# A change to a kernel

A Trainium2 kernel in Tile. Each change is traced through the code before it is run; then its result is given, and at the end why.

## The inputs

From the reference program:

~~~python
D_MODEL = 1024
BATCH = 1
SEQ = 512
DEPTH = 1
DEC_BATCH = 8
DEC_SEQ = 4
PAST_LEN = 2048
PAGE_SIZE = 128
MIX_WIDTH = D_MODEL
HEAD_DIM = 64
N_ATT_HEADS = (MIX_WIDTH // 2) // HEAD_DIM
ATT_WIDTH = N_ATT_HEADS * HEAD_DIM
N_ML_HEADS = 4
ML_WIDTH = MIX_WIDTH - ATT_WIDTH
ML_DK = ML_WIDTH // N_ML_HEADS
ML_DV = ML_DK
DILATED_PATTERNS = ((128, 1), (512, 4), (2048, 16))
MAX_WINDOW = 2048
ROPE_THETA = 10000.0
D_FF = 256 * ((8 * D_MODEL // 3 + 255) // 256)
ML_CHUNK = 128
NORM_EPS = 1e-6
IN_WIDTH = 3 * ATT_WIDTH + 4 * ML_WIDTH + 2 * N_ML_HEADS
kernel_name = "hymba_dilated_swa_mlstm_macaron_step"
_drawn_inputs = setup_inputs
def setup_inputs(seed: int = 0) -> dict:
    key = jax.random.key(seed)
    ks = jax.random.split(key, 24)
    f32 = jnp.float32
    def nrm(k, shape, scale):
        return jax.random.normal(k, shape, f32) * scale
    def gain(k, shape):
        return 1.0 + 0.02 * jax.random.normal(k, shape, f32)
    win_buf = min(MAX_WINDOW, PAST_LEN)
    return {
        'x_prompt': nrm(ks[0], (BATCH, SEQ, D_MODEL), 1.0),
        'x_sample': nrm(ks[1], (DEC_BATCH, DEC_SEQ, D_MODEL), 1.0),
        'cache_k_win': nrm(ks[2], (DEPTH, DEC_BATCH, win_buf, N_ATT_HEADS, HEAD_DIM), 1.0),
        'cache_v_win': nrm(ks[3], (DEPTH, DEC_BATCH, win_buf, N_ATT_HEADS, HEAD_DIM), 1.0),
        'state_C': nrm(ks[4], (DEPTH, DEC_BATCH, N_ML_HEADS, ML_DK, ML_DV), 0.3),
        'state_n': nrm(ks[5], (DEPTH, DEC_BATCH, N_ML_HEADS, ML_DK), 0.3),
        'state_m': jax.random.uniform(ks[6], (DEPTH, DEC_BATCH, N_ML_HEADS), f32, 0.0, 4.0),
        'ffn1_norm': gain(ks[7], (DEPTH, D_MODEL)),
        'ffn1_w_gate': nrm(ks[8], (DEPTH, D_MODEL, D_FF), D_MODEL ** -0.5),
        'ffn1_w_up': nrm(ks[9], (DEPTH, D_MODEL, D_FF), D_MODEL ** -0.5),
        'ffn1_w_down': nrm(ks[10], (DEPTH, D_FF, D_MODEL), D_FF ** -0.5),
        'mix_norm': gain(ks[11], (DEPTH, D_MODEL)),
        'w_in': nrm(ks[12], (DEPTH, D_MODEL, IN_WIDTH), D_MODEL ** -0.5),
        'q_norm': gain(ks[13], (DEPTH, HEAD_DIM)),
        'k_norm': gain(ks[14], (DEPTH, HEAD_DIM)),
        'b_igate': nrm(ks[15], (DEPTH, N_ML_HEADS), 0.1),
        'b_fgate': jnp.linspace(3.0, 6.0, N_ML_HEADS, dtype=f32)[None, :] + nrm(ks[16], (DEPTH, N_ML_HEADS), 0.1),
        'ml_out_norm': gain(ks[17], (DEPTH, N_ML_HEADS, ML_DV)),
        'w_out': nrm(ks[18], (DEPTH, MIX_WIDTH, D_MODEL), MIX_WIDTH ** -0.5),
        'ffn2_norm': gain(ks[19], (DEPTH, D_MODEL)),
        'ffn2_w_gate': nrm(ks[20], (DEPTH, D_MODEL, D_FF), D_MODEL ** -0.5),
        'ffn2_w_up': nrm(ks[21], (DEPTH, D_MODEL, D_FF), D_MODEL ** -0.5),
        'ffn2_w_down': nrm(ks[22], (DEPTH, D_FF, D_MODEL), D_FF ** -0.5),
    }
def setup_inputs(seed=0):
    import zlib
    import numpy as np
    out = dict(_drawn_inputs(seed))
    spreads = {}
    factors = {'ffn1_norm': 3.079,
     'q_norm': 26.935,
     'k_norm': 8.515,
     'b_igate': 8.0,
     'ml_out_norm': 25.181,
     'ffn2_norm': 7.66}
    for name, (base, spread) in spreads.items():
        noise = np.random.default_rng([zlib.crc32(name.encode()), seed]).standard_normal(out[name].shape)
        drawn = base * np.exp(spread * noise) if base else spread * noise
        out[name] = __import__('jax').numpy.asarray(drawn.astype(out[name].dtype))
    for name, factor in factors.items():
        out[name] = (out[name] * factor).astype(out[name].dtype)
    return out
~~~

## The kernel

This version passes the check below. Parts that the changes do not touch are left out, as marked.

~~~python
from collections import deque
from contextlib import ExitStack
import concourse.bass as bass
import concourse.tile as tile
from concourse import mybir
from concourse._compat import with_exitstack
F32 = mybir.dt.float32
F32R = mybir.dt.float32r
AF = mybir.ActivationFunctionType
OP = mybir.AluOpType
AX = mybir.AxisListType
PSUM = bass.MemoryType.PSUM
DRAM = bass.MemoryType.DRAM
P = 128
D = 1024
S = 512
B = 8
T = 4
NS = B * T
N = S + NS
HN = N // 2
KD = D // P
# ... lines 23 to 26 left out
PAST = 2048
# ... lines 28 to 33 left out
CH = S // P
FAR = 6
NK = P + T
G = B * NH
V1 = P + 1
HB = B // 2
KS = float(P) ** -0.5
NT2 = 61
SCORE_AHEAD = 1.5
SCORE_PRIO = 1
# ... lines 44 to 51 stand in the diff
        self.threads = []
        self.free = {"mm": [0.0] * 2, "aux": [0.0] * 4}
        self.port = deque(maxlen=8)
    def spawn(self, gen, prio=5, at=0.0, aux=0, cond=None):
        self.threads.append([prio, len(self.threads), at, aux, cond, gen])
        self.threads.sort(key=lambda h: h[0])
    def avail(self, kind, n):
        return n <= len(self.free[kind])
    def take(self, kind, n):
        self.free[kind].sort()
        for _ in range(n):
            self.t = max(self.t, self.free[kind].pop(0))
    def done(self, *tiles, kind="aux"):
        for p in tiles:
            self.free[kind].append(self.used[p.tensor.name][0] + 0.2)
    def runnable(self, h):
        if h[2] > self.t or (h[4] is not None and not h[4]()):
# ... lines 69 to 79 left out
    def poll(self):
        again = True
        while again:
            again = False
            for h in list(self.threads):
                if h in self.threads and self.runnable(h):
                    self.resume(h)
                    again = True
                    break
# ... lines 89 to 95 stand in the diff
            self.poll()
            if not cond():
                self.idle()
    def finish(self):
        self.poll()
        while self.threads:
            self.idle()
    def tensor_engine(self, at, cost):
        while self.busy and self.busy[0][1] < at - 3.4:
            self.busy.popleft()
        load = sum(b - max(a, at - 3.4) for a, b in self.busy)
        if load < 1.0:
            self.warm = False
        elif load > 3.0:
            self.warm = True
        end = at + cost * (1 if self.warm else 2)
        if self.busy and at - self.busy[-1][1] < 0.02:
            self.busy[-1][1] = end
        else:
            self.busy.append([at, end])
        return end, end
    def R(self, *aps):
        return max(self.ready.get(a.tensor.name, (0.0, ""))[0] for a in aps) + 0.2
    def U(self, *aps):
        return max(self.used.get(a.tensor.name, (0.0, ""))[0] for a in aps) + 0.2
    def after(self, seen, aps, eng):
        t = 0.0
        for a in aps:
            end, by = seen.get(a.tensor.name, (0.0, eng))
            if by == eng == "dma" and seen is self.used:
# ... lines 126 to 128 left out
    def issue(self, eng, cost, outs, ins, port=False):
        at = max(self.after(self.ready, ins, eng), self.after(self.used, outs, eng))
        if eng == "pe":
            self.t, end = self.tensor_engine(max(self.t, at), cost)
        elif eng == "dma":
            self.clock["hw"] = max(self.clock["hw"], at, self.t) + (0.65 if size(outs[0]) < 1024 else 0.47)
            end = self.clock[eng] = max(self.clock[eng], self.clock["hw"] + 0.65) + cost
            end += 0.77
        else:
            at = max(self.clock[eng], at, self.t)
            if port and eng == "dve":
                for a, b in self.port:
                    at = b if a <= at < b else at
            end = self.clock[eng] = at + cost
            if port and eng == "pool":
                self.port.append((at, end))
        for a in outs:
            self.ready[a.tensor.name] = (end, eng)
        for a in list(ins) + list(outs):
            if end >= self.used.get(a.tensor.name, (0.0, ""))[0]:
                self.used[a.tensor.name] = (end, eng)
def size(ap):
    n = 1
    for x in ap.shape[1:]:
        n *= x
    return n
class Engine:
    def __init__(self, order, name, raw):
        self.order, self.name, self.raw = order, name, raw
    def cost(self, op, out, ins, kw):
        n = max([size(out)] + [size(a) for a in ins])
# ... lines 160 to 166 stand in the diff
            if func in TABLES and TABLES[func] != self.order.table:
                self.order.table = TABLES[func]
                extra = 1.3
            extra += 0.19 if "accum_out" in kw else 0.0
            return extra + (0.18 if op == "copy" else 0.26) + n * 0.75e-3
        if self.name == "pool":
            return 0.1 + n * (2.3e-3 if op == "tensor_tensor" else 1.0e-3 if op == "memset" else 3.4e-3)
        if op == "reciprocal":
# ... lines 175 to 180 left out
    def __getattr__(self, op):
        fn = getattr(self.raw, op)
        def call(*args, **kw):
            if op == "activation":
                func = args[2]
                if TABLES.get(func) == 1 and self.order.table != 1:
                    self.raw.preload_act_table_set("natural_log_exp_and_others")
# ... lines 188 to 191 left out
            outs = [kw[k] for k in ("out", "accum_out") if k in kw]
            if "out" not in kw:
                outs.append(aps.pop(0))
            ins = aps + [v for k, v in kw.items() if isinstance(v, bass.AP) and k not in ("out", "accum_out")]
            c = self.cost(op, kw.get("out", args[0] if args else None), ins, kw)
            if op == "dma_start" and self.name == "pool":
                self.order.issue("pool", 1.0, [], ins)
                self.order.issue("dma", 0.1, outs, ins)
            else:
                port = op != "memset" and (len(ins) > 1 or op in ("tensor_scalar", "tensor_copy")) and all(
                    a.space == bass.MemoryType.SB for a in ins)
                self.order.issue(self.name, c, outs, ins, port)
# ... lines 204 to 206 left out
def hybrid_layer_kernel(ctx: ExitStack, tc: tile.TileContext, I: dict, C: dict, O: list):
    nc = tc.nc
    (y_prompt, y_sample, k_win_p, v_win_p, k_new_s, v_new_s, C_p, n_p, m_p, C_s, n_s, m_s) = O
    I = {k: (v[0] if v.shape[0] == 1 else v) for k, v in I.items()}
    gp = ctx.enter_context(tc.tile_pool(name="glob", bufs=1))
    wp = ctx.enter_context(tc.tile_pool(name="weights", bufs=1))
    pmm = ctx.enter_context(tc.tile_pool(name="pmm", bufs=2, space=PSUM))
    pax = ctx.enter_context(tc.tile_pool(name="pax", bufs=4, space=PSUM))
    dram = ctx.enter_context(tc.tile_pool(name="scratch", bufs=1, space=DRAM))
    ctx.enter_context(tc.manual_schedule())
    od = Order()
    act, dve, pool = Engine(od, "act", nc.scalar), Engine(od, "dve", nc.vector), Engine(od, "pool", nc.gpsimd)
    dma = Engine(od, "dma", nc.sync)
    dma2 = pool
    R, U, done = od.R, od.U, od.done
    def halves(ap):
        return ap.rearrange("p (a b) -> p a b", a=2)
    def aux():
        return pax.tile([P, 512], F32, name="aux", tag="aux")
    def bc(ap, axis, n):
        a = ap.unsqueeze(axis)
        shape = list(a.shape)
        shape[axis] = n
        return a.broadcast_to(shape)
    def t2(name, shape=(P, N), dt=F32):
        return gp.tile(list(shape), dt, name=name, tag="t2", bufs=NT2)
    def small(name, shape, bufs=1):
        return gp.tile(list(shape), F32, name=name, tag=name, bufs=bufs)
    def mm(out, lhsT, rhs, start=True, stop=True, beside=False, **kw):
        nc.tensor.matmul(out, lhsT, rhs, start=start, stop=stop, **kw)
        n = size(rhs)
        od.issue("pe", 0.05 if beside else n / (2180.0 if rhs.dtype == F32R else 595.0), [out], [lhsT, rhs])
    def tr(out, in_, idn):
        nc.tensor.transpose(out, in_, idn)
        od.issue("pe", 0.107, [out], [in_])
    def copy(out, in_):
# ... lines 243 to 255 stand in the diff
    dve.memset(epsc, EPS)
    xT = [None] * KD
    class Norm:
        def __init__(self, g0):
            self.g0 = g0
            self.x = [None] * KD
            self.begun = self.n = 0
            self.rows = False
            self.rb = None
        def add(self, m):
            x = xT[m]
            yield R(x) - 0.3
            g = gcol[:, self.g0 + m:self.g0 + m + 1]
            xh, xl = t2("xh", dt=F32R), t2("xl", dt=F32R)
            first = self.begun == 0
            self.begun += 1
            act.activation(xh, x, AF.Copy, scale=g)
            if self.rows:
                yield R(xh) - 0.3
                dve.scalar_tensor_tensor(xl, x, g, xh.bitcast(F32), op0=OP.mult, op1=OP.subtract)
                self.x[m] = (xh, xl)
                return
            sq = t2("sq")
            act.activation(sq, x, AF.Square)
            yield R(xh) - 0.3
            dve.scalar_tensor_tensor(xl, x, g, xh.bitcast(F32), op0=OP.mult, op1=OP.subtract)
            self.x[m] = (xh, xl)
            if first:
                self.acc = sq
            else:
                yield R(sq) - 0.3
                dve.tensor_tensor(self.acc, self.acc, sq, op=OP.add)
            self.n += 1
            if self.n == KD:
                od.spawn(self.finish(), 1, R(self.acc) - 0.2, 2)
        def finish(self):
            ms = aux(), aux()
            y, t = t2("rb"), t2("nt")
            for h in range(2):
                h_ = slice(h * HN, (h + 1) * HN)
                mm(ms[h][:, :HN], onesd, self.acc[:, h_])
                act.activation(t[:, h_], ms[h][:, :HN], AF.Ln, bias=epsc)
                act.activation(y[:, h_], t[:, h_], AF.Exp, scale=-0.5)
                act.activation(t[:, h_], y[:, h_], AF.Square)
            for h in range(2):
                h_ = slice(h * HN, (h + 1) * HN)
                dve.scalar_tensor_tensor(t[:, h_], ms[h][:, :HN], EPS, t[:, h_], op0=OP.add, op1=OP.mult)
                dve.tensor_scalar(t[:, h_], t[:, h_], -0.5, 1.5, op0=OP.mult, op1=OP.add)
                dve.tensor_tensor(y[:, h_], y[:, h_], t[:, h_], op=OP.mult)
            done(*ms)
            self.rb = y
            yield 0.0
        def xs(self, k):
            return self.x[k]
    class FastNorm(Norm):
# ... lines 311 to 336 stand in the diff
            for b in range(CH):
                dve.tensor_scalar(dg[:, b * P:(b + 1) * P], ident, y[:, b:b + 1], float(D), op0=OP.mult, op1=OP.mult)
            dve.tensor_scalar(ds, ident[0:NS, 0:NS], y[0:NS, CH:CH + 1], float(D), op0=OP.mult, op1=OP.mult)
            yield R(dg, ds) - 0.2, 2
            pa, pb_ = aux(), aux()
            for b in range(CH):
                mm(pa[:, b * P:(b + 1) * P], onesd, dg[:, b * P:(b + 1) * P])
            mm(pb_[:, 0:NS], onesd[0:NS], ds)
            r = t2("rb")
            copy(r[:, 0:S], pa)
            copy(r[:, S:N], pb_[:, 0:NS])
            done(pa, pb_)
            self.rb = r
            od.spawn(self.operands(), 2, R(r) - 0.2, 0, lambda: self.x[KD - 1] is not None)
        def finish(self):
            yield from super().finish()
            od.spawn(self.operands(), 2, R(self.rb) - 0.2)
        def half(self, h, j):
            o = t2("xn", (P, 2, HN))
            h_ = slice(h * HN, (h + 1) * HN)
            for i in range(2):
                m = 2 * j + i
                dve.scalar_tensor_tensor(o[:, i], xT[m][:, h_], gcol[:, self.g0 + m:self.g0 + m + 1], self.rb[:, h_],
                                         op0=OP.mult, op1=OP.mult)
            return o
        def split(self, name, j, t):
            hi, lo = t2("oh", (P, 2, HN), F32R), t2("ol", (P, 2, HN), F32R)
            yield R(t) - 0.3
            act.copy(hi, t)
            yield R(hi) - 0.3
            dve.tensor_tensor(lo, t, hi.bitcast(F32), op=OP.subtract)
            self.ops[(name, j)] = (hi, lo)
        def operands(self):
            left = [self.half(0, j) for j in range(2)]
            for j in range(2):
                yield from self.split("b11", j, left[j])
            right = [self.half(1, j) for j in range(2)]
            ts = []
            for j in range(2):
                t = t2("xd", (P, 2, HN))
                dve.tensor_tensor(t, right[j], left[j], op=OP.subtract)
                yield from self.split("t1", j, t)
                ts.append(t)
            low = []
            for j in range(2):
                low.append(self.half(1, 2 + j))
                dve.tensor_tensor(ts[j], low[j], ts[j], op=OP.subtract)
# ... lines 384 to 386 left out
            for j in range(2):
                dve.tensor_tensor(right[j], low[j], right[j], op=OP.subtract)
                yield from self.split("t3", j, right[j])
            left = []
            for j in range(2):
                left.append(self.half(0, 2 + j))
                yield from self.split("b21", j, left[j])
            for j in range(2):
                dve.tensor_tensor(ts[j], left[j], ts[j], op=OP.subtract)
                yield from self.split("t4", j, ts[j])
        def op(self, name, k):
            o = self.ops.get((name, k // 2))
            return o and (o[0][:, k % 2], o[1][:, k % 2])
    x_d = dram.tile([KD, P, N], F32, name="x_d")
    def spill():
        yield 0, 0, lambda: n2.n == KD
        for m in range(KD):
            yield R(xT[m]) - 0.3
            dma.dma_start(x_d[m], xT[m])
            xT[m] = None
            yield od.t + 1.0
    def reload():
        yield 0, 0, lambda: at[0] >= first_out - 1
        for m in range(KD):
            x = t2("x")
            dma.dma_start(x, x_d[m])
            xT[m] = x
            yield od.t + 1.0
    def rsqrt(y, v, t):
        act.activation(t, v, AF.Ln)
        act.activation(y, t, AF.Exp, scale=-0.5)
        act.activation(t, y, AF.Square)
        yield R(t) - 0.3
        dve.tensor_tensor(t, t, v, op=OP.mult)
        dve.tensor_scalar(t, t, -0.5, 1.5, op0=OP.mult, op1=OP.add)
        dve.tensor_tensor(y, y, t, op=OP.mult)
    class Raw:
        def __init__(self, w, r0, nk, cols, *more):
            self.w, self.cols = w, cols
            self.parts = [(r0, nk)] + list(more)
# ... lines 427 to 439 stand in the diff
                    dma.dma_start(self.t[:, k0:k0 + nk, :n * P], rows[:, c0:c0 + n * P].rearrange("(k p) c -> p k c", p=P))
                else:
                    for i, c in enumerate(self.cols):
# ... lines 443 to 467 stand in the diff
            self.left, self.t = 1, None
        def load(self):
            self.t = wp.tile([P, 8, 256], F32, name="wraw", tag="wraw", bufs=3)
            for i, w in enumerate(self.ws):
                rows = w[self.r0:self.r0 + 4 * P, self.c0:self.c0 + 2 * P]
                dma.dma_start(self.t[:, 4 * i:4 * i + 4], rows.rearrange("(k p) c -> p k c", p=P))
    class Fast:
        steps = (("b11", "a"), ("t1", "c"), ("t2", "a"), ("b22", "c"), ("t3", "a"), ("b21", "b"), ("t4", "a"))
# ... lines 476 to 478 left out
        def split(self, n):
            def wtile(name, dt):
                return wp.tile([P, 8, P], dt, name=name, tag="wsp", bufs=8)
# ... lines 482 to 486 left out
            if n == 0:
                src = a11
            elif n == 1:
                src = self.s = wtile("ws", F32)
                dve.tensor_tensor(src, a21, a22, op=OP.add)
            elif n == 2:
                src = self.s
                dve.tensor_tensor(src, src, a11, op=OP.subtract)
            elif n == 3:
                src = self.s
                dve.tensor_tensor(src, a12, src, op=OP.subtract)
            elif n == 4:
                src = a21
                dve.tensor_tensor(src, a11, src, op=OP.subtract)
            else:
                src = a12 if n == 5 else a22
            yield R(src) - 0.3
            hi, lo = wtile("whi", F32R), wtile("wlo", F32R)
            act.copy(hi, src)
            yield R(hi) - 0.3
            dve.tensor_tensor(lo, src, hi.bitcast(F32), op=OP.subtract)
            if n == 4:
                self.top.left = 0
            if n == 6:
                self.low.left = 0
            self.w[n] = (hi, lo)
    at, unit, used = [0], [0], [0]
    def run(jobs):
        raws = []
        pos, n = [], 0
        for j in jobs:
            for r in (j.top, j.low) if isinstance(j, Fast) else (j.raw,):
                if r and r not in raws:
                    raws.append(r)
            pos.append(n)
            n += 7 if isinstance(j, Fast) else 2
        def loader():
            for n, r in enumerate(raws):
                if n >= 3:
                    old = raws[n - 3]
                    yield 0, 0, lambda: old.left == 0
                    yield U(old.t)
                if r.t is None:
                    r.load()
            yield 0
        def splitter():
            for n, j in enumerate(jobs):
                if isinstance(j, Fast):
                    for s in range(7):
                        raw = j.low if s else j.top
                        yield 0, 0, lambda: unit[0] >= pos[n] + s - (3 if s == 1 else 2) and raw.t is not None
                        yield from j.split(s)
# ... lines 539 to 544 stand in the diff
        od.spawn(loader(), 0)
        od.spawn(splitter(), 1)
        od.poll()
        def slot():
            od.need(lambda: od.avail("mm", 1))
            od.take("mm", 1)
            ps = pmm.tile([P, 2, 512], F32, name="mm", tag="mm")
# ... lines 552 to 560 stand in the diff
                    for h in hs:
                        mm(ps[:, h, :HN], w[:, k, :], x[:, h * HN:(h + 1) * HN],
                           start=j.start and k == 0 and a == 0, stop=j.stop and k == j.nk - 1 and a == 2)
                od.poll()
        def finish(j, ps):
            if j.stop:
                od.spawn(j.after(ps[:, :, :HN], ps), 0)
                od.poll()
        kept = [None]
        def fast(j, more):
            bank = {"a": kept[0] or slot()}
            for n, (name, b) in enumerate(j.steps):
                unit[0] += n > 0
                od.need(lambda: j.w[n] is not None)
                hi, lo = j.w[n]
                if n == 1:
                    od.need(lambda: sum(f <= od.t for f in od.free["aux"]) >= 2)
# ... lines 578 to 581 left out
                for i in range(2):
                    ps = bank[b][i] if b == "c" else bank[b][:, i]
                    for k in range(4):
                        od.need(lambda: j.op(name, k) is not None)
                        xh, xl = j.op(name, k)
                        for a, (w, x) in enumerate(((hi, xh), (hi, xl), (lo, xh))):
                            mm(ps[:, :HN], w[:, 4 * i + k, :], x, start=n in (0, 1, 5) and k == 0 and a == 0,
                               stop=k == 3 and a == 2, skip_group_check=True)
                        od.poll()
                od.spawn(j.post(n, bank, more), 0)
# ... lines 592 to 606 stand in the diff
                fast(j, isinstance(jobs[i + 3], Fast))
                continue
            if j.start:
                ps = slot()
            if j is jobs[-1]:
                for h in range(2):
                    products(j, ps, range(j.nk), (h,))
                    od.spawn(last_half(h, ps[:, h, :HN]), 0)
                    od.poll()
                continue
            products(j, ps, range(j.nk))
            finish(j, ps)
    def ffn_jobs(pre, get_norm, after):
        wg, wu, wd = I[pre + "_w_gate"], I[pre + "_w_up"], I[pre + "_w_down"]
        jobs = []
        for f0, f1 in zip(PARTS, PARTS[1:]):
# ... lines 623 to 625 left out
            def gate(f, zg=zg):
                def post(ps, full):
                    z = t2("zg")
                    yield 0, 0, lambda: get_norm().rb is not None
                    dve.tensor_tensor(halves(z), ps, halves(get_norm().rb), op=OP.mult)
                    done(full, kind="mm")
                    yield R(z) - 0.5
                    act.activation(z, z, AF.Silu)
                    zg[f] = z
                return post
            def hidden(f, z, hs=hs):
                yield R(z) - 0.3
                hh, hl = t2("hh", dt=F32R), t2("hl", dt=F32R)
                act.copy(hh, z)
                yield R(hh) - 0.3
                dve.tensor_tensor(hl, z, hh.bitcast(F32), op=OP.subtract)
                hs[f] = (hh, hl)
            def up(f, zg=zg, hidden=hidden):
                def post(ps, full):
                    z = t2("zu")
                    yield 0, 0, lambda: zg[f] is not None
                    dve.tensor_tensor(halves(z), ps, halves(get_norm().rb), op=OP.mult)
                    done(full, kind="mm")
# ... lines 649 to 652 left out
            def both(f, hidden=hidden):
                q, h, left = {}, [None, None], [2, 2]
# ... lines 655 to 667 left out
                def post(n, bank, more):
# ... lines 669 to 672 left out
                    elif n == 1:
                        t = keep("p5")
                        for i in range(2):
                            yield R(c[i]) - 0.3
                            act.copy(t[:, i], c[i][:, :HN])
                    elif n == 2:
                        yield R(a) - 0.3
                        act.copy(keep("p6"), a[:, :, :HN])
# ... lines 681 to 694 left out
                    elif n == 5:
# ... lines 696 to 699 left out
                        if not more:
                            done(b, kind="mm")
                        yield R(z) - 0.3
                        yield from gated(0, 0, z)
                    else:
# ... lines 705 to 707 left out
                        done(a, kind="mm")
                return post
            xs = lambda k: get_norm().x[k]
            op = lambda name, k: get_norm().op(name, k)
            for f in range(0, nf, 2):
                c0 = (f0 + f) * P
                if f0 + f >= PLAIN:
                    jobs.append(Fast(Halves((wg, wu), 0, c0), Halves((wg, wu), 4 * P, c0), op, both(f)))
                    continue
                cols = [c0, c0 + P]
                ru = Raw(wu, 0, 8, cols)
                if jobs or f0 or f:
# ... lines 720 to 726 stand in the diff
                    dve.scalar_tensor_tensor(halves(xT[m]), ps, 0.5, halves(xT[m]), op0=OP.mult, op1=OP.add)
                    done(full, kind="mm")
                    if last:
                        yield from after(m)
                    yield 0
                return post
            for m in range(0, KD, 2):
                r = Raw(wd, f0 * P, nf, [m * P, (m + 1) * P])
                for c in range(2):
                    jobs.append(Job(r, c, lambda k, hs=hs: hs[k], down(m + c)))
        return jobs
# ... lines 738 to 758 stand in the diff
        pg_ = aux()
# ... lines 760 to 783 stand in the diff
    def const(name, shape):
        t = small("c_" + name, shape)
        loads.append((t, C[name]))
        return t
    loads = []
    graw = small("graw", (P, KD, 8))
    loads.append((graw, w_in[:, 3584:3592].rearrange("(k p) c -> p k c", p=P)))
    grow = small("grow", (32, P))
    pool.memset(grow, 0.0)
    for i, n in enumerate(("mix_norm", "ffn2_norm")):
        loads.append((grow[8 * i + 8:8 * i + 16], I[n].rearrange("(m p) -> m p", p=P)))
    loads.append((grow[24:28], I["ml_out_norm"]))
    for i, n in enumerate(("q_norm", "k_norm")):
        g = I[n]
        r_ = [grow[28 + 2 * i + a:29 + 2 * i + a].rearrange("o (e d) -> o e d", e=2) for a in range(2)]
        loads.append((r_[0], sub(g, 0, [[0, 1], [0, 2], [1, HD]])))
        loads.append((r_[1][:, :, 0:32], sub(g, 32, [[0, 1], [0, 2], [1, 32]])))
        loads.append((r_[1][:, :, 32:64], sub(g, 0, [[0, 1], [0, 2], [1, 32]])))
# ... lines 802 to 807 left out
    bi, bf, m0 = small("bi", (NM, 1)), small("bf", (NM, 1)), small("m0", (NM, B))
    loads.append((bi, I["b_igate"].rearrange("(h o) -> h o", o=1)))
    loads.append((bf, I["b_fgate"].rearrange("(h o) -> h o", o=1)))
    loads.append((m0, I["state_m"].rearrange("b h -> h b")))
    ones_r = small("ones_r", (NM, P))
    nrow = small("nrow", (B * NM, P))
    loads.append((nrow, I["state_n"].rearrange("b h d -> (b h) d")))
    n0, nS, nP = small("n0", (P, B, NM)), small("nS", (P, B, NM)), small("nP", (P, NM))
    cols = small("cols", (P, CH + 1, 3, 32))
    big = {}
    def masks_in():
        yield 0, 0, lambda: at[0] >= last_fast + 2
        a = wp.tile([P, 8, P], F32, name="ca", tag="wsp", bufs=8).rearrange("p k c -> p (k c)")
        b = wp.tile([P, 4 * P + NK + 2 * FAR * 32], F32, name="cb", tag="wsp", bufs=8)
        n = 0
        for t, names in ((a, (("maskA", S), ("bmask", 2 * NS), ("caus", P), ("ones", NS))), (b, (("maskR", 4 * P + NK),))):
            n = 0
            for name, w in names:
                big[name] = t[:, n:n + w]
                dma.dma_start(big[name], C[name])
# ... lines 828 to 858 left out
    def rope(dst, g, i, last):
        zs, sqs = [None] * 2, [None] * 2
        def scales():
            yield 0, 0, lambda: rb() is not None
            if not rb2:
                rb2.append(t2("rb2", (64, N)))
                act.activation(rb2[0], rb()[0:64], AF.Square)
            yield R(rb2[0], *sqs) - 0.2, 2
            v, y, t = t2("rv", (64, N)), t2("ry", (64, N)), t2("rw", (64, N))
            mss = aux(), aux()
            for h, ms in enumerate(mss):
                h_ = slice(h * HN, (h + 1) * HN)
                for e in range(2):
                    mm(ms[32 * e:32 * e + 32, :HN], big["ones"], sqs[e][:, h_], beside=e > 0, tile_position=(0, 32 * e))
                dve.tensor_tensor(v[:, h_], ms[0:64, :HN], rb2[0][:, h_], op=OP.mult)
            done(*mss)
            yield R(v) - 0.3
            act.activation(t, v, AF.Ln, bias=epsc[0:64])
            act.activation(y, t, AF.Exp, scale=-0.5)
            act.activation(t, y, AF.Square)
            yield R(y) - 0.3
            dve.tensor_tensor(y, y, rb()[0:64], op=OP.mult)
            yield R(t) - 0.3
            dve.scalar_tensor_tensor(t, v, EPS, t, op0=OP.add, op1=OP.mult)
            dve.tensor_scalar(t, t, -0.5, 1.5, op0=OP.mult, op1=OP.add)
            dve.tensor_tensor(y, y, t, op=OP.mult)
            yield R(y)
            n = 2 * i + g
            for e in range(2):
                dma.dma_start(y_d[n, 2 * e:2 * e + 2], y[32 * e:32 * e + 2])
            ys = t2("rs"), t2("rs")
            for e in range(2):
                for d in range(2):
                    dma.dma_start(ys[e][64 * d:64 * d + 64], sub(y_d, (4 * n + 2 * e + d) * N, [[0, 64], [1, N]]))
            for e in range(2):
                yield R(zs[e], ys[e]) - 0.3
                q = t2("rq")
                dve.tensor_tensor(q, zs[e], ys[e], op=OP.mult)
                dst[2 * g + e] = q
            od.spawn(last(g), 2, R(*dst[2 * g:2 * g + 2]))
        def half(e):
            def post(ps, full):
                yield 0, 0, lambda: i in tabs
                raw, r, z, sq = t2("rz"), t2("rr"), t2("rz2"), t2("rs")
# ... lines 903 to 986 left out
    def far_scores():
        order = [(b, i) for b in range(B) for i in range(FAR)]
        ks, qs = {}, {}
# ... lines 990 to 1025 left out
    def near_scores():
# ... lines 1027 to 1036 left out
        for g in range(2):
            kts = []
            ks = [load_cache(kc, 4 * g + b4, FAR) for b4 in range(2)]
# ... lines 1040 to 1093 left out
        done(full, kind="mm")
# ... lines 1095 to 1099 left out
        act.activation(y, y, AF.Exp, scale=-1.0)
# ... lines 1101 to 1167 left out
    def attn_pair(j, po, qbs):
        for qb in qbs:
            nk = qb + 1
# ... lines 1171 to 1184 left out
            for e in range(2):
                act.activation(s2[e][:, 0:w], s2[e][:, 0:w], AF.Exp, bias=mx[:, e:e + 1], scale=0.125,
                               accum_out=dn[:, e:e + 1])
# ... lines 1188 to 1225 left out
    def sample_soft(g, out):
# ... lines 1227 to 1237 left out
        sa = t2("scA", (P, S))
# ... lines 1239 to 1245 left out
        dve.tensor_reduce(nm, mx, axis=AX.X, op=OP.max)
# ... lines 1247 to 1249 left out
        act.activation(sa, sa, AF.Exp, bias=nm, scale=0.125, accum_out=dn[:, 0:1])
# ... lines 1251 to 1269 left out
    def sample_att():
# ... lines 1271 to 1277 left out
        for g in range(2):
# ... lines 1279 to 1284 left out
            pa_, pb_, dn = o[0]
# ... lines 1286 to 1394 left out
    def ml_head(h):
# ... lines 1396 to 1429 left out
        ss = small("ss", (P, CH + 1), 2)
# ... lines 1431 to 1494 left out
        for i, c0 in enumerate(C0):
# ... lines 1496 to 1501 left out
            for b in range(HB):
                at_ = S + T * (HB * i + b) + T - 1
# ... lines 1504 to 1560 left out
    jobs.append(Job(None, 0, mxs, gates, split=gate_split))
# ... lines 1562 to 1583 left out
    def store(m):
        yield R(xT[m]), 2
        pa, pb_ = aux(), aux()
# ... lines 1587 to 1627 left out
def constants():
# ... lines 1629 to 1633 left out
    pos = np.concatenate([np.arange(S), PAST + np.tile(np.arange(T), B)]).astype(f)
# ... lines 1635 to 1676 left out
def kernel(**inputs):
# ... lines 1678 to 1684 left out
    for name in _INS:
        a = _np.ascontiguousarray(inputs[name])
        arrays[f"in_{name}_dram"] = a
        ins[name] = nc.dram_tensor(f"in_{name}_dram", a.shape, _mybir.dt.from_np(a.dtype), kind="ExternalInput").ap()
# ... lines 1689 to 1691 left out
    for i, (shape, dtype) in enumerate(_OUTS):
        dt = _mybir.dt.from_np(_np.dtype(dtype))
        outs.append(nc.dram_tensor(f"out_{i}_dram", shape, dt, kind="ExternalOutput").ap())
# ... lines 1695 to 1698 left out
~~~

## The check

Each version is built for the chip and then run in the instruction-level simulator with its race detector on. The run must end, and the outputs must be finite and agree with the reference within bounds. A version can fail by a data race, a semaphore race, a deadlock, NaN or inf, wrong values, a read of memory that it has not written, or a refusal by the build. The simulator fills memory that was never written with NaN and refuses most reads of bytes that still belong to an earlier tile. Tile gives a tile its slot at its first write; tiles of one tag take their slots in the order in which the code first writes them, while other ready work may be reordered; a deadlock over slots is found when the kernel is built.

## Change 1, to the kernel above

~~~diff
--- before.py
+++ after.py
@@ -44,8 +44,9 @@
 TABLES = {AF.Silu: 0, AF.Exp: 1, AF.Ln: 1}
 class Order:
     def __init__(self):
-        self.t = 0.0
-        self.clock = {"act": 0.0, "dve": 0.0, "pool": 0.0, "dma": 0.0, "hw": 0.0}
+        self.t = 0.8
+        self.clock = {"act": 3.1, "dve": 0.8, "pool": 0.8, "dma": 0.0, "hw": 0.0}
+        self.filler = None
         self.busy, self.warm = deque(), False
         self.ready, self.used = {}, {}
         self.table = None
@@ -89,7 +90,9 @@
     def idle(self):
         later = [h[2] for h in self.threads if h[2] > self.t] + [f for f in self.free["aux"] if f > self.t]
         assert later, "nothing left to wait for"
-        self.t = min(later)
+        while self.filler and self.t < min(later) - 0.15:
+            self.filler()
+        self.t = max(self.t, min(later))
         self.poll()
     def need(self, cond):
         while not cond():
@@ -160,7 +163,7 @@
         sbuf = all(a.space == bass.MemoryType.SB for a in [out] + ins)
         if self.name == "dma":
             b = 4 * size(out) * out.shape[0]
-            return max(0.1, b / (3.6e5 if self.order.t > 15.0 else 2.7e5))
+            return max(0.1, b / (3.6e5 if self.order.t > 15.0 else 3.2e5))
         if self.name == "act":
             func = kw.get("func")
             extra = 0.0
@@ -243,13 +246,17 @@
         (act.copy if od.clock["act"] <= od.clock["dve"] + 0.1 else dve.tensor_copy)(out, in_)
     def sub(ap, offset, dims):
         return bass.AP(tensor=ap.tensor, offset=ap.offset + offset, ap=dims)
+    xsm = I["x_sample"].flatten_outer_dims()
     ident = small("ident", (P, P))
-    dma.dma_start(ident, C["ident"])
+    gcol = small("gcol", (P, 32))
+    grow1 = small("grow1", (KD, P))
+    xst = [t2("xst", (NS, 512)) for _ in range(2)]
+    for n, (t, a) in enumerate([(ident, C["ident"]), (grow1, I["ffn1_norm"].rearrange("(m p) -> m p", p=P))]
+                               + [(xst[c], xsm[:, c * 512:(c + 1) * 512]) for c in range(2)]):
+        nc.scalar.dma_start(t, a)
+        od.ready[t.tensor.name] = (2.4 + 0.5 * n, "dma")
     nc.scalar.preload_act_table_set("natural_log_exp_and_others")
     od.table = 1
-    gcol = small("gcol", (P, 32))
-    grow1 = small("grow1", (KD, P))
-    dma.dma_start(grow1, I["ffn1_norm"].rearrange("(m p) -> m p", p=P))
     onesd = small("onesd", (P, P))
     dve.memset(onesd, 1.0 / D)
     epsc = small("epsc", (P, 1))
@@ -311,26 +318,30 @@
         def __init__(self, g0):
             super().__init__(g0)
             self.ops = {}
-        def from_rows(self, blocks):
+        def from_rows(self, blocks, last):
             self.rows = True
-            ssa, ssd = small("ssa", (P, 2, 2)), small("ssd", (P, 3, 2))
+            sums = {e: small("ss" + e, (P, CH + 1, 4)) for e in ("act", "dve")}
+            for t in sums.values():
+                pool.memset(t, 0.0)
+            work = [(R(x) - 0.2, x[:, b], P, b, c) for c, x in enumerate(blocks) for b in range(CH)]
+            work += [(R(x) - 0.2, x, NS, CH, c) for c, x in enumerate(last)]
+            for at_, x, n, b, c in work:
+                yield at_, 0, lambda: min(od.clock[e] for e in sums) < od.t + 0.15
+                e = min(sums, key=od.clock.get)
+                o = sums[e][0:n, b, c:c + 1]
+                j = t2("sj", (P, size(x)))[0:n]
+                if b < CH:
+                    reads[c] -= 1
+                if e == "act":
+                    act.activation(j, x, AF.Square, accum_out=o)
+                else:
+                    dve.tensor_tensor_reduce(out=j, in0=x, in1=x, scale=1.0, scalar=0.0, op0=OP.mult, op1=OP.add,
+                                             accum_out=o)
+            od.spawn(self.scales(*sums.values()), 0, R(*sums.values()) - 0.2)
+        def scales(self, sa, sd):
             v, y, t = (small(n, (P, CH + 1)) for n in ("rsv", "rsy", "rst"))
-            pool.memset(ssd, 1.0)
-            for c in range(2):
-                xb, xs_ = blocks[c]
-                for b, x in enumerate(xb + [xs_]):
-                    yield R(x) - 0.2
-                    n = NS if b == CH else P
-                    j = t2("sj", (P, 512))
-                    if b < 2:
-                        act.activation(j[0:n], x, AF.Square, accum_out=ssa[:, b, c:c + 1])
-                    else:
-                        dve.tensor_tensor_reduce(out=j[0:n], in0=x, in1=x, scale=1.0, scalar=0.0, op0=OP.mult,
-                                                 op1=OP.add, accum_out=ssd[0:n, b - 2, c:c + 1])
-            od.spawn(self.scales(ssa, ssd, v, y, t), 0, R(ssa, ssd) - 0.2)
-        def scales(self, ssa, ssd, v, y, t):
-            dve.tensor_tensor(v[:, 0:2], ssa[:, :, 0], ssa[:, :, 1], op=OP.add)
-            dve.tensor_tensor(v[:, 2:5], ssd[:, :, 0], ssd[:, :, 1], op=OP.add)
+            dve.tensor_tensor(sa, sa, sd, op=OP.add)
+            dve.tensor_reduce(out=v, in_=sa, axis=AX.X, op=OP.add)
             dve.tensor_scalar(v, v, 1.0 / D, EPS, op0=OP.mult, op1=OP.add)
             yield from rsqrt(y, v, t)
             dg, ds = t2("dg", (P, S)), t2("ds", (NS, NS))
@@ -427,13 +438,14 @@
             self.nk = sum(n for _, n in self.parts)
             self.left = len(cols)
             self.t = None
+            self.pieces = [(0, self.nk)]
         def load(self):
             self.t = wp.tile([P, 8, 256], F32, name="wraw", tag="wraw", bufs=3)
             self.load_cols()
         def load_cols(self):
             c0, n = self.cols[0], len(self.cols)
             together = all(c == c0 + i * P for i, c in enumerate(self.cols))
-            k0 = 0
+            k0, self.at = 0, []
             for r0, nk in self.parts:
                 rows = self.w[r0:r0 + nk * P]
                 if together:
@@ -443,25 +455,30 @@
                         dma.dma_start(self.t[:, k0:k0 + nk, i * P:(i + 1) * P],
                                       rows[:, c:c + P].rearrange("(k p) c -> p k c", p=P))
                 k0 += nk
+                self.at.append(R(self.t) - 0.2)
+            if len(self.at) > len(self.pieces):
+                self.at = self.at[-1:]
     class Job:
         def __init__(self, raw, c, xs, after, start=True, stop=True, split=None):
             self.raw, self.c, self.xs, self.after = raw, c, xs, after
             self.start, self.stop, self.custom = start, stop, split
             self.nk = raw.nk if raw else KD
-            self.w = None
+            self.w, self.wk = None, 0
         def split(self):
             hi = wp.tile([P, 8, P], F32R, name="whi", tag="wsp", bufs=8)
             lo = wp.tile([P, 8, P], F32R, name="wlo", tag="wsp", bufs=8)
-            nk = self.nk
             if self.custom:
                 self.custom(hi, lo)
-            else:
-                src = self.raw.t[:, :nk, self.c * P:(self.c + 1) * P]
-                act.copy(hi[:, :nk], src)
+                self.w, self.wk = (hi, lo), self.nk
+                return
+            for t, (a, b) in zip(self.raw.at, self.raw.pieces):
+                src = self.raw.t[:, a:b, self.c * P:(self.c + 1) * P]
+                yield t - 0.1
+                act.copy(hi[:, a:b], src)
                 yield R(hi) - 0.3
-                dve.tensor_tensor(lo[:, :nk], src, hi[:, :nk].bitcast(F32), op=OP.subtract)
-                self.raw.left -= 1
-            self.w = (hi, lo)
+                dve.tensor_tensor(lo[:, a:b], src, hi[:, a:b].bitcast(F32), op=OP.subtract)
+                self.w, self.wk = (hi, lo), b
+            self.raw.left -= 1
     class Halves:
         def __init__(self, ws, r0, c0):
             self.ws, self.r0, self.c0 = ws, r0, c0
@@ -539,6 +556,8 @@
                 else:
                     ahead = 3 if n and isinstance(jobs[n - 1], Fast) else 4
                     yield 0, 0, lambda: unit[0] >= pos[n] - ahead and (j.raw is None or j.raw.t is not None)
+                    if n in (2, 3):
+                        yield 0, 0, lambda: not any(reads[2 * n - 4:2 * n - 2])
                     if j.raw:
                         yield R(j.raw.t) - 0.3
                     yield from j.split()
@@ -552,9 +571,9 @@
             od.poll()
             return ps
         def products(j, ps, ks, hs=(0, 1)):
-            od.need(lambda: j.w is not None)
-            hi, lo = j.w
             for k in ks:
+                od.need(lambda: j.wk > k)
+                hi, lo = j.w
                 od.need(lambda: j.xs(k) is not None)
                 xh, xl = j.xs(k)
                 for a, (w, x) in enumerate(((hi, xh), (hi, xl), (lo, xh))):
@@ -592,15 +611,19 @@
                 od.poll()
             kept[0] = bank["b"] if more else None
         first = [(j, slot()) for j in jobs[:2]]
-        for ks in (range(0, 4), range(4, 8)):
-            for i, (j, ps) in enumerate(first):
-                for k in ks:
-                    products(j, ps, (k,))
-                    used[0] = max(used[0], k + 1)
-                    od.poll()
-                if 7 in ks:
-                    finish(j, ps)
-                    at[0], unit[0] = i + 1, pos[i + 1]
+        def filler():
+            mm(first[1][1][:, 1, 3 * P:4 * P - 64], onesd, onesd[:, 0:64], skip_group_check=True)
+        od.filler = filler
+        for i, ks in ((0, (0, 1)), (0, (2, 3)), (1, (0, 1, 2, 3)), (0, (4, 5)), (1, (4, 5)), (0, (6, 7)), (1, (6, 7))):
+            j, ps = first[i]
+            for k in ks:
+                products(j, ps, (k,))
+                used[0] = max(used[0], k + 1)
+                od.poll()
+            if 7 in ks:
+                finish(j, ps)
+                at[0], unit[0] = i + 1, pos[i + 1]
+        od.filler = None
         for i, j in enumerate(jobs[2:]):
             at[0], unit[0] = i + 2, pos[i + 2]
             if isinstance(j, Fast):
@@ -720,7 +743,9 @@
                     rg = [Raw(wg, 0, 8, cols)] * 2
                     jobs += [Job(rg[i], i, xs, gate(f + i)) for i in range(2)]
                 else:
-                    jobs += [Job(Raw(wg, 0, 8, [cols[i]]), 0, xs, gate(f + i)) for i in range(2)]
+                    rg = Raw(wg, 0, 4, cols[:1], (4 * P, 4)), Raw(wg, 0, 8, cols[1:])
+                    rg[0].pieces = [(0, 4), (4, 8)]
+                    jobs += [Job(rg[i], 0, xs, gate(f + i)) for i in range(2)]
                 jobs += [Job(ru, i, xs, up(f + i)) for i in range(2)]
             def down(m, last=f1 == NF):
                 def post(ps, full):
@@ -738,21 +763,15 @@
     n1, n2, n3 = FastNorm(0), Norm(8), FastNorm(16)
     jobs = ffn_jobs("ffn1", lambda: n1, n2.add)
     last_fast = max(n for n, j in enumerate(jobs) if isinstance(j, Fast))
+    reads = [2 + CH] * 4
     xp4 = I["x_prompt"].rearrange("(b p) d -> p b d", p=P)
-    xsm = I["x_sample"].flatten_outer_dims()
     xin = []
-    for c in range(2):
-        xs_ = t2("xst", (NS, 512))
-        blocks = []
-        for b in range(CH):
-            xb = t2("xt", (P, 512))
-            dma.dma_start(xb, xp4[:, b, c * 512:(c + 1) * 512])
-            blocks.append(xb)
-        dma.dma_start(xs_, xsm[:, c * 512:(c + 1) * 512])
-        xin.append((blocks, xs_))
-        if c == 0:
-            jobs[0].raw.load()
-            jobs[1].raw.load()
+    for c in range(4):
+        xb = wp.tile([P, CH, 256], F32, name="xt", tag="wsp", bufs=8)
+        dma.dma_start(xb, xp4[:, :, c * 256:(c + 1) * 256])
+        xin.append(xb)
+        if c < 2:
+            jobs[c].raw.load()
     jobs[2].raw.load()
     def start():
         yield R(grow1), 1
@@ -760,24 +779,24 @@
         tr(pg_[:, 0:KD], grow1, ident[0:KD, 0:KD])
         dve.tensor_copy(gcol[:, 0:KD], pg_[:, 0:KD])
         done(pg_)
-        for c in range(2):
-            blocks, xs_ = xin[c]
-            for m in range(4):
-                x = t2("x")
-                yield R(xs_, *blocks), 2, lambda: 4 * c + m < used[0] + 4
-                pa, pb_ = aux(), aux()
-                for b in range(CH):
-                    tr(pa[:, b * P:(b + 1) * P], blocks[b][:, m * P:(m + 1) * P], ident)
-                tr(pb_[:, 0:NS], xs_[:, m * P:(m + 1) * P], ident[0:NS, 0:NS])
-                yield R(pb_) - 0.3
-                copy(x[:, 0:S], pa)
-                copy(x[:, S:N], pb_[:, 0:NS])
-                xT[4 * c + m] = x
-                done(pa, pb_)
-                od.spawn(n1.add(4 * c + m), 0)
+        for m in range(KD):
+            blocks, xs_ = xin[m // 2], xst[m // 4]
+            x = t2("x")
+            yield R(xs_, blocks), 2, lambda: m < used[0] + 4
+            pa, pb_ = aux(), aux()
+            for b in range(CH):
+                tr(pa[:, b * P:(b + 1) * P], blocks[:, b, m % 2 * P:(m % 2 + 1) * P], ident)
+            reads[m // 2] -= 1
+            tr(pb_[:, 0:NS], xs_[:, m % 4 * P:(m % 4 + 1) * P], ident[0:NS, 0:NS])
+            yield R(pb_) - 0.3
+            copy(x[:, 0:S], pa)
+            copy(x[:, S:N], pb_[:, 0:NS])
+            xT[m] = x
+            done(pa, pb_)
+            od.spawn(n1.add(m), 0)
         yield 0
     od.spawn(start(), 1)
-    od.spawn(n1.from_rows(xin), 2)
+    od.spawn(n1.from_rows(xin, xst), 2)
     rb = lambda: n2.rb
     w_in, w_out = I["w_in"], I["w_out"]
     mxs = n2.xs
~~~

### Trace

1. The diff, hunk by hunk.
   - `Order.__init__`: new start clocks and `self.filler`.
   - `idle`: calls the filler while `self.t < min(later) - 0.15`.
   - DMA cost constant changed.
   - Setup: `ident`, `grow1` and two `xst` tiles (tag t2) load from the scalar queue.
   - `from_rows`/`scales`: `ssact`, `ssdve` [128,5,4], zeroed, with squares shared between two engines.
   - `Raw.pieces`, `Raw.at`, `Job.wk`: the split may come in two pieces.
   - Splitter: jobs 2 and 3 wait on `reads`.
   - `products`: waits `j.wk > k`.
   - First two jobs: new k order, plus a filler matmul into `first[1][1][:, 1, 384:448]` (tag mm, PSUM).
   - `ffn_jobs`: raw 0 has two parts.
   - x arrives as four `xt` tiles in tag wsp; `start` is re-indexed.

2. Clocks. `t`, `clock` and the cost constants steer the emission order in Python and, in `copy` and `from_rows`, the choice of engine. Semaphores come from tracked accesses, so a wrong estimate leaves out no wait. The emission order does matter for the filler, taken in step 7.

3. Setup loads. Does anyone read `gcol`, `grow1` or `xst` before a write? `nc.scalar.dma_start(t, a)` writes `ident`, `grow1` and both `xst` tiles ahead of `start`. `dve.tensor_copy(gcol[:, 0:KD], ...)` still fills gcol before `n1.add`. An HWDGE load from the scalar queue is plain, with no cast, which the Trainium skill's DMA page allows from ACT. Closed.

4. Sums. `pool.memset(t, 0.0)` covers all 128×5×4 words. Each prompt piece writes `sums[e][0:128, b, c]`, c=0..3, b=0..3. The sample pieces write `[0:32, 4, 0]` and `[0:32, 4, 1]`.
   - Slots that one engine did not take stay 0, so `sa + sd` then a reduce over the last dim of [128,5,4] into [128,5] is the full sum.
   - Rows 32..127 of column 4 are 0, and `EPS` is added before Ln, so no inf arises.
   - `sj` for the sample is [128,512] cut to 32 rows; the tag already holds 544 columns. The operands are SBUF on ACT and DVE. Clean.

5. The wsp slots. An `xt` tile is 4×256×4 = 4096 bytes per partition, the same as 8×128×4. Four `xt` plus hi/lo of jobs 0 and 1 make 8 of 8 buffers. Could job 2's hi and lo wait for ever on `xt` readers emitted later?
   - `reads = [2 + CH] * 4` is 6 each: `start` takes 2 (m = 2c, 2c+1) and `from_rows` takes 4.
   - n=2 waits on reads[0:2], n=3 on reads[2:4], so all readers of the two tiles being recycled are already issued.
   - Those readers do not depend on job 2. The x gate `m < used[0] + 4` needs used ≥ 4 for m=7, and job 0 reaches that at k=3. No cycle.

6. Pieces. For job 0, parts (0,4) and (512,4) give `at` two entries and pieces (0,4),(4,8). `wk` goes 4, then 8, and `products` for k=0..3 runs after `hi[:, 0:4]` and `lo[:, 0:4]` are issued; k=4 needs wk=8. Other raws, apart from the first gate raw of ffn2, which `ffn_jobs` builds in the same way, have one piece, with `at` trimmed to the last entry. Custom jobs set `wk = self.nk`. Indices agree: `xin[m // 2]`, block columns `m % 2`, `xst[m // 4]`, columns `m % 4`; m=0 gives tile 0 columns 0..127, m=5 gives tile 2 columns 128..255 and xst[1] columns 128..255, m=7 gives tile 3.

7. The filler. `mm(first[1][1][:, 1, 3 * P:4 * P - 64], onesd, onesd[:, 0:64], skip_group_check=True)` uses the helper's default `start=True, stop=True`.
   - The tile is [128,2,512] fp32, so index 1 is one 2 KiB bank. Job 1's right half uses columns 0..271 of that bank (HN = 544/2 = 272), the filler 384..447. The data columns are disjoint.
   - Do the written bits stay disjoint too? The Trainium skill's PSUM page says a `first_mm` matmul clears the bits over the whole 2 KiB bank on each quadrant written. The output spans 128 partitions, so all bits of columns 0..271 are cleared. The next matmul without the flag then overwrites the partial sum instead of adding, with no error.
   - `skip_group_check` silences only a check; it does not change the flag.

8. When the filler may be emitted. The list runs job 0 k=0,1; job 0 k=2,3; job 1 k=0..3; job 0 k=4,5; job 1 k=4,5; job 0 k=6,7; job 1 k=6,7. `od.filler = None` comes only after all seven.
   - Before job 1's k=0 a filler is harmless: `start=j.start and k == 0 and a == 0` clears the bank again and overwrites.
   - From job 1's k=0 on, the group in bank 1 is open until k=7, a=2. In that span `od.need(lambda: j.xs(k) is not None)` for k=4..7 may call `idle`, and any gap above 0.15 emits a filler there. No line restricts it to the time before job 1 opens.

9. Does such a gap occur? By the model's numbers a 512 KiB load costs 1.64 us. x0 ends near 4.3, raw 0 near 6.0, x1 near 7.6, raw 1 near 9.2, x2 near 10.9, x3 near 12.5.
   - One k of one job is six matmuls of 272/2180 = 0.125, that is 0.75 us warm. Job 0 k=2,3 ends near 11.5 and job 1 k=0..3 near 14.5.
   - m=4..7 each need five transposes, two copies, a scaled copy and a subtract. Copies, splits and 18 square passes sum to roughly 30 us on two engines from 4.3 on, so m=6 and m=7 come out around 16 to 18, against a demand near 17.5.
   - The margin is thin, and polls come only once per k, which adds delay to each stage. A gap above 0.15 at one of the four k is likely but not provable, since some cost lines are left out.

10. Effect of one such filler. Suppose it lands before job 1's k=4. Then hi·xh of k=4 overwrites columns 0..271 of bank 1, losing k=0..3 for the right half of gate f=1, 272 columns. The result is finite and flows through Silu into the FFN. PE writes complete in order, so no race appears. Columns 384..447 are never read.

11. Weighing. Slots, sums, pieces and loads close. The remaining fault is the filler's start flag in the open bank of job 1: it gives finite wrong sums whenever the queue idles after job 1 begins. The riskiest access is that matmul, and no printed line closes it; only a schedule without gaps would spare it. The forecast is wrong values, with real room for a pass.

Verdict before the run: it gives wrong values (chance of passing: 40 in 100).

### Result

The version passed the check.

## Why change 1 passed

A near version deadlocked:

~~~text
DeadlockException: Deadlock detected!
Tile wlo_298 (needed by I-325, InstTensorTensor from kernel.py::191) is waiting for a slot of tag 'wsp' of pool 'weights' (bufs=8); all of that tag's slots are held by whi_171, whi_229, whi_297, wlo_172, wlo_230, xt_91, xt_95, xt_97.
Tile wraw_438 (needed by I-439, InstDMACopy from kernel.py::191) is waiting for a slot of tag 'wraw' (without tag= or offset=, a tile's tag is its name) of pool 'weights' (bufs=3); all of that tag's slots are held by wraw_238, wraw_281, wraw_99.
If the tiles on a line above must be live at the same time, raise bufs= for their tag or give some of them another tag.
  line 1708, in kernel: with _tile.TileContext(nc) as tc:
~~~

From that version to this one:

~~~diff
--- before.py
+++ after.py
@@ -331,4 +331,6 @@
                 o = sums[e][0:n, b, c:c + 1]
                 j = t2("sj", (P, size(x)))[0:n]
+                if b < CH:
+                    reads[c] -= 1
                 if e == "act":
                     act.activation(j, x, AF.Square, accum_out=o)
@@ -555,4 +557,6 @@
                     ahead = 3 if n and isinstance(jobs[n - 1], Fast) else 4
                     yield 0, 0, lambda: unit[0] >= pos[n] - ahead and (j.raw is None or j.raw.t is not None)
+                    if n in (2, 3):
+                        yield 0, 0, lambda: not any(reads[2 * n - 4:2 * n - 2])
                     if j.raw:
                         yield R(j.raw.t) - 0.3
@@ -760,4 +764,5 @@
     jobs = ffn_jobs("ffn1", lambda: n1, n2.add)
     last_fast = max(n for n, j in enumerate(jobs) if isinstance(j, Fast))
+    reads = [2 + CH] * 4
     xp4 = I["x_prompt"].rearrange("(b p) d -> p b d", p=P)
     xin = []
@@ -782,4 +787,5 @@
             for b in range(CH):
                 tr(pa[:, b * P:(b + 1) * P], blocks[:, b, m % 2 * P:(m % 2 + 1) * P], ident)
+            reads[m // 2] -= 1
             tr(pb_[:, 0:NS], xs_[:, m % 4 * P:(m % 4 + 1) * P], ident[0:NS, 0:NS])
             yield R(pb_) - 0.3
~~~

The easiest place to break was the `wsp` tag with `bufs=8`. Four `xt` tiles and the hi/lo pairs of jobs 0 and 1 fill all eight slots, so the pair of job 2 needs slots that `xt` tiles hold.

The code closes this with `if n in (2, 3):` and `not any(reads[2 * n - 4:2 * n - 2])`. Each entry of `reads` starts at 6: four squares and two sets of transposes. Job 2 is split only after every reader of tiles 0 and 1 is in the code, and job 3 after those of tiles 2 and 3. The subtract that writes the new `wlo` therefore stands behind those readers.

The near version lacks both decrements and the gate. Its message says `wlo_298`, needed by I-325, waits while `whi_297`, two other pairs and `xt_91`, `xt_95`, `xt_97` hold the tag. One `xt` slot had thus been released and a second had not. Likely a remaining reader stood behind I-325 on an engine queue; the message does not name it. The `wraw_438` wait is likely a consequence.

The filler's start flag is a separate risk. The pass fits a schedule with no filler inside job 1's open group, but no output shows that schedule.

On a chip. No chip run of this version is shown, and a pass in the simulator leaves that open.

The trace in hindsight. Step 9 went wrong. It called a gap above 0.15 "likely but not provable", and step 11 turned that into the forecast. A filler needs a failing `od.need` between job 1's k=0 and its last matmul, and a `later` time more than 0.15 ahead. Step 8 named the calls, but none was traced to such a gap; a rough total of "roughly 30 us on two engines" stood in for it. The printed code shows only that a filler there is allowed. The order of `ks` narrows where it can arise but does not rule it out: job 0 takes k=4,5 before job 1 does, and k=6,7 likewise. For those k, job 1 meets x operands that job 0 has already waited for, so its own call for them cannot idle. Only job 0's calls at k=4 to 7 for x can; they come after job 1's k=0, so a gap there would fall inside job 1's open group.

Step 7's rule, that `first_mm` clears the whole bank's bits, comes from the Trainium skill's PSUM page. The pass does not refute it, and a filler inside the open group is not run as far as the result shows. Step 5 closed the slot risk correctly.

To carry over. When staging tiles share a full tag with later operands, check that every reader of a staging tile is emitted before the write that needs its slot. When a fault depends on an idle gap, trace which wait can idle before forecasting it.
